# A change to a kernel

A Trainium2 kernel in raw Bass. Each change is traced through the code before it is run; then its result is given, and at the end why.

## The inputs

From the reference program:

~~~python
D_MODEL = 1024
BATCH = 1
SEQ = 512
DEPTH = 1
CHUNK = 64
N_MEM = 256
HEAD_DIM = 64
D_MIX = D_MODEL
FOX_HEADS = D_MIX // 2 // HEAD_DIM
CHK_HEADS = D_MIX // 2 // HEAD_DIM
D_FOX = FOX_HEADS * HEAD_DIM
D_CHK = CHK_HEADS * HEAD_DIM
LEFT_CHUNKS = 8
BAND = (LEFT_CHUNKS + 1) * CHUNK
MAX_REL = 128
N_REL = 2 * MAX_REL + 1
Q_BLOCK = 128
MEM_HEADS = 4
MEM_HEAD_DIM = D_MODEL // MEM_HEADS
D_FF = 4 * D_MODEL
EPS = 1e-6
D_IN = 3 * D_FOX + FOX_HEADS + 3 * D_CHK
D_MIX_2 = D_MODEL
ATT_HEADS = 8
ATT_KV_HEADS = 2
ATT_HEAD_DIM = 64
WINDOW = 128
ATT_BLOCK = 128
GLA_HEADS = 4
GLA_DK = 64
GLA_DV = 128
GLA_GATE_RANK = 16
GLA_TAU = 16.0
GLA_CHUNK = 64
PEER_HEADS = 8
PEER_QDIM = 256
N_KEYS = 128
N_EXPERTS = N_KEYS * N_KEYS
PEER_TOPK = 16
PEER_BLOCK = 128
NORM_EPS = 1e-6
ATT_Q_W = ATT_HEADS * ATT_HEAD_DIM
ATT_KV_W = ATT_KV_HEADS * ATT_HEAD_DIM
GLA_QK_W = GLA_HEADS * GLA_DK
GLA_V_W = GLA_HEADS * GLA_DV
IN_WIDTH = sum(IN_SIZES)
_drawn_inputs = setup_inputs
def setup_inputs(seed=0):
    out = dict(first_inputs(seed))
    for name, value in second_inputs(seed + 1).items():
        if name != "x":
            out[name + "_2"] = value
    return out
def setup_inputs(seed=0):
    import zlib
    import numpy as np
    out = dict(_drawn_inputs(seed))
    spreads = {}
    factors = {'b_ada_2': 6.126,
     'norm1_w_2': 8.0,
     'attn_sinks_2': 8.0,
     'gla_gate_bias_2': 8.0,
     'gla_norm_w_2': 8.0,
     'norm2_w_2': 8.0,
     'peer_wq_2': 7.655,
     'peer_subkeys_2': 7.643,
     'peer_u_2': 8.0,
     'peer_v_2': 7.606,
     'final_norm_w_2': 2.736}
    for name, (base, spread) in spreads.items():
        noise = np.random.default_rng([zlib.crc32(name.encode()), seed]).standard_normal(out[name].shape)
        drawn = base * np.exp(spread * noise) if base else spread * noise
        out[name] = __import__('jax').numpy.asarray(drawn.astype(out[name].dtype))
    for name, factor in factors.items():
        out[name] = (out[name] * factor).astype(out[name].dtype)
    return out
~~~

## The kernel

This version passes the check below. Parts that the changes do not touch are left out, as marked.

~~~python
from contextlib import ExitStack
import numpy as np
import concourse.bass as bass
from concourse import mybir
F32 = mybir.dt.float32
F32R = mybir.dt.float32r
BF16 = mybir.dt.bfloat16
U32 = mybir.dt.uint32
ALU = mybir.AluOpType
ACT = mybir.ActivationFunctionType
AX = mybir.AxisListType
P = 128
TOK = 512
NB = TOK // P
D = 1024
KT = D // P
COLS = 512
# ... lines 18 to 25 left out
MEM = 256
MB = MEM // P
MEM_HEADS = 4
MEM_HD = D // MEM_HEADS
FF_T = 4 * D // P // 2
# ... lines 31 to 37 left out
TOPK = 16
SLOTS = PEER_HEADS * TOPK
N_KEYS = 128
CAND_PARTS = [(0, 1, 16), (1, 1, 8), (2, 2, 5), (4, 4, 3), (8, 8, 1)]
CAND = sum(na * nb for _, na, nb in CAND_PARTS)
assert all(any(a0 <= a < a0 + na and TOPK // (a + 1) <= nb for a0, na, nb in CAND_PARTS) for a in range(TOPK))
RING = 8
TURNS = SLOTS // RING
QUARTERS = 4
CHUNKS = 2 * QUARTERS
SHARED = range(1, RING, 2)
W_SLOTS = 3
C_IN, C_OUT, C_MK, C_MV, C_MQ, C_MO, C_FF1, C_FF2, C_IN2, C_OUT2, C_END = (
    0, 12, 16, 20, 24, 28, 32, 40, 64, 74, 76)
G_IN, G_OUT, G_MK, G_MV, G_MQ, G_MO, G_FF1, G_FF2, G_IN2, G_OUT2 = (
    0, 24, 32, 40, 44, 52, 60, 76, 108, 130)
# ... lines 54 to 60 stand in the diff
    return G_OUT2 + LATE.index(event)
(N_MIX, N_Y, N_MEM, N_MEMPRE, N_MEMY, N_FF, N_ATT2, N_PEER) = range(8)
NORMED = [N_MEMPRE, N_FF, N_ATT2, N_PEER]
SCALED = [N_MIX, N_Y, N_MEMPRE, N_MEMY, N_FF, N_ATT2]
STATS = {N_MIX: 0, N_Y: 4, N_MEM: 12, N_MEMPRE: 14, N_FF: 18, N_ATT2: 22, N_PEER: 26}
# ... lines 66 to 75 left out
    return "swa", (u - U_SWA) // NB, u % NB, (P if u % NB == 0 else 2 * P)
def build(nc, A, out):
    ctx = ExitStack()
    with ctx:
        def sb(name, shape, dt=F32):
# ... lines 81 to 87 stand in the diff
            with ExitStack() as inner:
                return [inner.enter_context(nc.sbuf_tensor(name, shape, dt)) for name, shape, dt in shapes]
        HTH, = below(("h_T_high", [P, KT, TOK], F32R))
        HT = sb("h_T", [P, KT, TOK])
        HTL, = below(("h_T_low", [P, KT, TOK], F32R))
        GATE = sb("gate_rows", [P, 2, D])
        levelmask = sb("level_masks", [P, 8, P])
        FINROW = sb("final_gain_row", [P, D])
        WS, = below(("weights_split", [P, W_SLOTS, KT * COLS], F32R))
        W = sb("weights", [P, W_SLOTS, KT * COLS])
        _, WFL, WFH = below(("mixer_parts", [P, 14848], F32), ("w_forget_low", [P, KT * 72], F32R),
                            ("w_forget_high", [P, KT * 72], F32R))
        FHH, FHL = below(("hidden_high", [P, FF_T, TOK], F32R), ("hidden_low", [P, FF_T, TOK], F32R))
        AREA = sb("area", [P, 16384])
        SCR = sb("scratch", [P, 4096])
        GROW = sb("gain_row", [P, D])
        NWROW = sb("gla_norm_row", [P, COLS])
        ident = sb("ident", [P, P])
# ... lines 106 to 108 left out
        onesb = sb("ones_bf", [P, COLS], BF16)
# ... lines 110 to 129 left out
        def area(lo, n, **dims):
            v = AREA[:, lo:lo + n]
            return v.rearrange("p (a b) -> p a b", **dims) if dims else v
        fqT, fkT, cqT, ckT = (area(2048 * i, 2048, b=TOK) for i in range(4))
        wf = area(14848, KT * 72)
        fv, cv = area(8192, 2048, b=COLS), area(10240, 2048, b=COLS)
# ... lines 136 to 139 left out
        relb = area(13824, 2048, b=COLS)
        MX, memT = area(0, 2048, b=D), area(2048, 2048, b=MEM)
        mkT, mv, mqT = area(4096, 2048, b=MEM), area(6144, 2048, b=D), area(8192, 4096, b=TOK)
        aqT, akT, av = area(0, 2048, b=TOK), area(2048, 512), area(2560, 512, b=P)
        gqT, gkT = area(3072, 1024, b=TOK), area(4096, 1024, b=TOK)
        gv, gg = area(5120, 2048, b=COLS), area(7168, 2048, b=COLS)
        decay = area(9216, 1024, b=TOK)
        attd = area(10240, 2048, b=COLS)
        atto = area(12288, 3072, b=COLS)
# ... lines 149 to 154 stand in the diff
                               for lo, n in ((0, 2048), (2048, 1024), (3072, 1024)))
        score_bank = [bank[i] for i in (0, 1, 2, 7)]
        ada = SCR[:, 0:3072].rearrange("p (a b) -> p a b", b=D)
        crow = SCR[:, 3072:4096]
        diag = SCR[:, 0:2048].rearrange("p (a b) -> p a b", b=D)
        fade = SCR[:, 0:2048].rearrange("p (a j t) -> p a j t", a=2, j=2)
        masked = SCR[:, 2048:4096].rearrange("p (a b) -> p a b", b=COLS)
        gq2 = HT[:, 0:4, :].rearrange("p (a j) t -> p a j t", a=2)
        gk2 = HT[:, 4:8, :].rearrange("p (a j) t -> p a j t", a=2)
        def scr(lo, n, dt=None, **dims):
            v = SCR[:, lo:lo + n]
            v = v.bitcast(dt) if dt else v
            return v.rearrange("p (a b) -> p a b", **dims) if dims else v
        topv, topi = scr(0, 256, b=TOPK), scr(256, 256, U32, b=TOPK)
        topf, bestv = scr(512, 64, b=TOPK), scr(576, 128, b=TOPK)
# ... lines 170 to 176 stand in the diff
        onehot = [t[:, 0:TOPK * CAND].rearrange("p (k c) -> p k c", c=CAND)
                  for t in (levelmask[:].rearrange("p a b -> p (a b)"), SCR[:, 2048:3072])]
        acc = SCR[:, 3072:4096]
        wdiag = GROW[:, 0:P * len(SHARED)].rearrange("p (a b) -> p a b", b=P)
        x_landed = [sem(f"x_landed{b}") for b in range(NB)]
        consts_landed, c_landed, rows_landed = map(sem, ("consts_landed", "c_landed", "rows_landed"))
        row1_landed, row2_landed, row3_landed, mem_landed, sub_landed = map(sem, ("row1_landed", "row2_landed", "row3_landed", "mem_landed", "sub_landed"))
        w_landed = [sem(f"w_landed{i}") for i in range(W_SLOTS)]
        ada_landed = [sem(f"ada_landed{i}") for i in range(3)]
        rel_landed = [sem(f"rel_landed{i}") for i in range(4)]
        row_landed = [sem(f"row_landed{i}") for i in range(RING)]
        out_landed = sem("out_landed")
        w_used, ada_used, masks_ready, c_ready = map(sem, ("w_used", "ada_used", "masks_ready", "c_ready"))
        w_split_v, w_split, f_split, ident_ready, level_ready = map(sem, ("w_split_v", "w_split", "f_split", "ident_ready", "level_ready"))
        rstd_ready = sem("rstd_ready")
        scaled, squared, ff_added = map(sem, ("scaled", "squared", "ff_added"))
        ss_ready, xn_ready, tp_done, ht_ready = map(sem, ("ss_ready", "xn_ready", "tp_done", "ht_ready"))
        proj_done, proj_out = sem("proj_done"), sem("proj_out")
        post_ready, x_ready = sem("post_ready"), sem("x_ready")
        f_done, f_log = map(sem, ("f_done", "f_log"))
        diag_ready, gate_done, gate_ready = map(sem, ("diag_ready", "gate_done", "gate_ready"))
        head_ready, sc_done, mx_ready, p_ready = map(sem, ("head_ready", "sc_done", "mx_ready", "p_ready"))
        pt_done, pt_ready, pv_done, y_done = map(sem, ("pt_done", "pt_ready", "pv_done", "y_done"))
        z_done, z_log, decay_ready = map(sem, ("z_done", "z_log", "decay_ready"))
        fade_in, fade_out, gq_ready, gk_ready = map(sem, ("fade_in", "fade_out", "gq_ready", "gk_ready"))
# ... lines 202 to 211 stand in the diff
        act_step, dve_step, pool_step = sem("act_step"), sem("dve_step"), sem("pool_step")
        block = ctx.enter_context(nc.Block())
        chunks = [A["w_in"][i] for i in range(12)]
        for name in ("w_out", "w_mk", "w_mv", "w_mq", "w_mo"):
            chunks += [A[name][i] for i in range(4)]
# ... lines 217 to 232 left out
        def used(c):
            if ends[c]:
                return proj_done, sum(ends[:c + 1])
            return w_used, ends[:c + 1].count(0)
        @block.sync
        def _(sp):
# ... lines 239 to 248 left out
            for c in range(C_END):
                if c >= W_SLOTS:
                    sp.wait_ge(*used(c - W_SLOTS))
                width = chunks[c].shape[-1]
                sp.dma_start(W[:, c % W_SLOTS, 0:width], chunks[c]).then_inc(w_landed[c % W_SLOTS], 16)
# ... lines 254 to 264 left out
                if c == C_OUT + 2:
                    for h in range(HEADS):
# ... lines 267 to 270 left out
                        sp.dma_start(relb[:, h % 4, :], bass.AP(A["rel"].tensor, h * REL_W, [[1, P], [1, TOK]])).then_inc(rel_landed[h % 4], 16)
# ... lines 272 to 279 left out
            sp.wait_ge(proj_done, G_OUT2)
            sp.dma_start(subT, A["subkeys"]).then_inc(sub_landed, 16)
# ... lines 282 to 284 left out
            sp.dma_start(wq[:, 0, :], A["w_pq"][0]).then_inc(wq_landed, 16)
            sp.wait_ge(go_ready, NB)
            for i in range(1, 4):
                sp.dma_start(wq[:, i, :], A["w_pq"][i]).then_inc(wq_landed, 16)
            for b in range(NB):
                sp.wait_ge(fin_ready, b + 1)
                sp.dma_start(out[b], XN[:, b, :]).then_inc(out_landed, 16)
            sp.wait_ge(out_landed, 16 * NB)
        @block.gpsimd
        def _(pool):
            steps = [0]
            def link(ins):
                steps[0] += 1
                ins.then_inc(pool_step, 1)
                pool.wait_ge(pool_step, steps[0])
# ... lines 300 to 306 left out
            pool.affine_select(ident[:], ident[:], [[-1, P]], ALU.not_equal, 1.0, 0, 1).then_inc(ident_ready, 1)
# ... lines 308 to 329 left out
            pool.wait_ge(proj_done, G_OUT2)
# ... lines 331 to 340 left out
            def keys(l):
# ... lines 342 to 344 left out
                pool.tensor_tensor(gk2[:, l % 2], gkT, fade[:, l % 2], ALU.mult).then_inc(gk_ready, 1)
# ... lines 346 to 348 left out
            for l in range(7):
                for b in range(NB):
# ... lines 351 to 354 left out
                    pool.tensor_tensor(attd[:, b, :], attd[:, b, :], masked[:, n % 4, :], ALU.add).then_inc(ga_added, 1)
# ... lines 356 to 359 left out
            for b in range(NB):
                for table in range(2):
                    src = A["peer_v"] if table else A["peer_u"]
                    for r in range(SLOTS):
                        k, turn = r % RING, TURNS * (2 * b + table) + r // RING
                        if table == 0 and r % (SLOTS // QUARTERS) == 0:
                            pool.wait_ge(expert_ready, QUARTERS * b + r // (SLOTS // QUARTERS) + 1)
                        if turn == 0 and k % 4 == 0:
                            pool.wait_ge(proj_done, late("out", NB - 1, k // 4) + 1)
                        pool.wait_ge(slot_free[k], turn + 1)
                        index = bass.IndirectOffsetOnAxis(ap=expert[:, b % 2, r:r + 1], axis=0)
                        pool.indirect_dma_start(ring[k], None, src, index).then_inc(row_landed[k], 16)
        @block.scalar
        def _(act):
            steps = [0]
            def link(ins):
                steps[0] += 1
                ins.then_inc(act_step, 1)
                act.wait_ge(act_step, steps[0])
            def root(i, width):
                act.activation(ssq[:, i:i + 1], ssq[:, i:i + 1], ACT.Sqrt, scale=1.0 / width, bias=epsc[:]).then_inc(ss_ready, 1)
            def normed(n, b):
                i = STATS[n] + b
                act.wait_ge(rstd_ready, NB * NORMED.index(n) + b + 1)
                act.activation(XN[:, b, :], X[:, b, :], ACT.Copy, scale=rstd[:, i:i + 1]).then_inc(xn_ready, 1)
# ... lines 385 to 405 left out
            def evac(g, dst, rows=P, width=COLS, scale=1.0, lo=0):
                act.wait_ge(proj_done, g + 1)
                src = bank[g % 4][0:rows, lo:lo + width]
                act.activation(dst, src, ACT.Copy, scale=scale).then_inc(proj_out, 1)
            def evac_post(s, first, following):
                for half in range(2):
                    for b in range(NB):
                        g = first + NB * half + b
                        to, t = XN[:, b, half * COLS:(half + 1) * COLS], psq[:, s, b, half:half + 1]
                        if s == 2:
                            act.wait_ge(ff_added, NB * half + b + 1)
                            act.activation(bank[NB * half + b][:], to, ACT.Square, accum_out=t).then_inc(proj_out, 1)
                        else:
                            src = bank[g % 4][:]
                            act.wait_ge(proj_done, g + 1)
                            link(act.copy(to, src))
                            act.activation(src, src, ACT.Square, accum_out=t).then_inc(proj_out, 1)
                        if half == 1:
                            act.wait_ge(proj_out, g + 1)
                            link(act.activation(t, t, ACT.Identity, bias=psq[:, s, b, 0:1]))
                            act.activation(t, t, ACT.Sqrt, scale=1.0 / D, bias=epsc[:]).then_inc(post_ready, 1)
# ... lines 427 to 435 left out
            def attention(lo, hi):
                for u in range(lo, hi + 4):
# ... lines 438 to 444 left out
                    if u < hi:
                        kind, h, b, n = unit(u)
# ... lines 447 to 452 left out
                        act.activation(prob[:, u % 4, 0:n], src, ACT.Exp, bias=nmax[:, u:u + 1],
                                       accum_out=rsum[:, u:u + 1]).then_inc(p_ready, 1)
# ... lines 455 to 481 left out
            for b in range(NB):
                for half in range(2):
                    i = STATS[N_Y] + 2 * b + half
                    link(act.activation(HT[:, 2 * b + half, :], XN[:, b, half * COLS:(half + 1) * COLS], ACT.Square,
                                        accum_out=ssq[:, i:i + 1]))
                    root(i, D // 2)
            act.wait_ge(mem_landed, 16)
            for b in range(MB):
                i = STATS[N_MEM] + b
                link(act.activation(AREA[:, 2048 + D * b:2048 + D * (b + 1)], MX[:, b, :], ACT.Square,
                                    accum_out=ssq[:, i:i + 1]))
# ... lines 493 to 495 left out
            for k in range(KT):
                act.wait_ge(tp_done, KT * N_MEM + k + 1)
                act.activation(memT[:, k, :], bank[4 + k % 4][:, 0:MEM], ACT.Copy,
                               scale=gcol[:, GC_MEMKV, k:k + 1]).then_inc(ht_ready, 1)
# ... lines 500 to 516 left out
            for r in range(2):
                for j in range(FF_T):
                    g = G_FF1 + G_ROUND * r + j
                    act.wait_ge(proj_done, g + 1)
                    link(act.activation(bank[g % 4][:], bank[g % 4][:], ACT.Relu))
                    act.activation(bank[g % 4][:], bank[g % 4][:], ACT.Square).then_inc(squared, 1)
                if r == 0:
                    for i in range(2 * NB):
                        act.wait_ge(proj_done, G_FF2 + i + 1)
                        act.copy(XN[:, i % NB, (i // NB) * COLS:(i // NB + 1) * COLS], bank[i][:]).then_inc(proj_out, 1)
# ... lines 527 to 536 left out
            for j in range(2):
                evac(g + 11 + j, gkT[:, j, :])
            evac(g + 13, glrT, rows=GLA_RANK)
# ... lines 540 to 543 left out
            link(act.activation(fade[:, 0], fade[:, 0], ACT.Exp, scale=-1.0))
            act.activation(fade[:, 0], fade[:, 0], ACT.Ln, bias=1.0).then_inc(z_log, 1)
            for b in range(NB):
                evac(g + 14 + b, gv[:, b, :])
            for b in range(NB):
                act.wait_ge(proj_done, g + 18 + b + 1)
                act.activation(gg[:, b, :], bank[(g + 18 + b) % 4][:], ACT.Silu).then_inc(proj_out, 1)
            for i in range(4):
                act.wait_ge(gate_done, i + 1)
                act.copy(GATE[:, i // 2, (i % 2) * COLS:(i % 2 + 1) * COLS], bank[4 + i][:]).then_inc(gate_ready, 1)
            attention(U_SWA, U_END)
            for l in range(len(GLA_HALVES)):
                act.wait_ge(fade_in, l + 1)
                act.activation(fade[:, l % 2], fade[:, l % 2], ACT.Exp, scale=-1.0 / GLA_TAU).then_inc(fade_out, 1)
# ... lines 558 to 562 left out
            for b in range(NB):
                act.wait_ge(go_done, b + 1)
                act.activation(masked[:, b, :], bank[4 + b][:], ACT.Square).then_inc(go_sq, 1)
                act.wait_ge(go_ss, b + 1)
                act.activation(ssy[:, b, :], ssy[:, b, :], ACT.Sqrt, scale=1.0 / GLA_DV, bias=epsc[:]).then_inc(go_rms, 1)
            def evac_late(kind, b):
                for i in range(16 if kind == "query" else 2):
                    g = late(kind, b, i)
# ... lines 571 to 582 stand in the diff
                            k = 4 * i + j
                            ins = act.activation(HT[:, k, b * P:(b + 1) * P], bank[g % 4][:, j * P:(j + 1) * P], ACT.Identity,
                                                 scale=scol[:, 1, k:k + 1], bias=mod[:, 24 + k:25 + k])
                        ins.then_inc(proj_out, 1)
# ... lines 587 to 593 stand in the diff
            def gelus(b):
                act.wait_ge(hid_ready, b + 1)
                act.activation(hid, hid, ACT.Gelu).then_inc(hid_gelu, 1)
            def final_squares(b):
                act.wait_ge(fin_x, b + 1)
                i = 30 + b
                link(act.activation(XN[:, b, :], X[:, b, :], ACT.Square, accum_out=ssq[:, i:i + 1]))
                act.activation(ssq[:, i:i + 1], ssq[:, i:i + 1], ACT.Sqrt, scale=1.0 / D, bias=epsc[:]).then_inc(fin_rms, 1)
            for kind, b in (("mixed", 0), ("mixed", 1), ("out", 0), ("mixed", 2), ("mixed", 3)):
                evac_late(kind, b)
            squares(N_PEER, 0)
            normed(N_PEER, 0)
            evac_late("out", 1)
            evac_late("turn", 0)
# ... lines 608 to 614 stand in the diff
            evac_queries(1)
            exponentials(0)
            for b in range(NB):
                gelus(b)
                act.wait_ge(wgt_ready, b + 1)
                base = TURNS * (2 * b + 1)
                with act.Fori(0, TURNS) as it:
                    for i, k in enumerate(SHARED):
                        act.wait_ge(slot_free[k], it + (base + 1))
                        act.activation(wdiag[:, i, :], ident[:], ACT.Copy,
                                       scale=wgt[:, bass.ds(it * RING + k, 1)]).then_inc(wdiag_ready, 1)
# ... lines 626 to 635 left out
        def _(pe):
            def transposes(n, src, blocks):
                for k in range(KT):
# ... lines 639 to 641 left out
                    for b in range(blocks):
                        ins = pe.transpose(bank[4 + j % 4][:, b * P:(b + 1) * P], src[:, b, k * P:(k + 1) * P], ident[:])
                    ins.then_inc(tp_done, 1)
            def begin(g, at=None):
                if g >= 4:
                    pe.wait_ge(proj_out, g - 3)
                return bank[g % 4 if at is None else at]
# ... lines 649 to 658 left out
            def tile_T(c, g, x, lo, m, width, wait=None):
                w, ps = arrived(c), begin(g)
                for k in range(KT):
                    if wait is not None:
# ... lines 663 to 665 left out
                ins.then_inc(proj_done, 1)
            def tiles_T(c, g, x, n, width, wait=None):
                for j in range(n):
                    tile_T(c + j // 2, g + j, x, j % 2 * P, P, width, wait if j == 0 else None)
            def tiles_tok(c, g, x, blocks, by_block=False):
                order = [(half, b) for half in range(2) for b in range(blocks)]
                for half, b in sorted(order, key=lambda hb: hb[1]) if by_block else order:
                    w = arrived(c + half)
                    ps = begin(g + b) if half == 0 else bank[(g + b) % 4]
# ... lines 675 to 677 left out
                    if half == 1:
                        ins.then_inc(proj_done, 1)
# ... lines 680 to 687 left out
            def attention(lo, hi):
                def scores(u):
                    kind, h, b, n = unit(u)
                    ps = score_bank[u % 4][:, 0:n]
# ... lines 692 to 712 left out
                def turn(u):
                    n = unit(u)[3]
                    pe.wait_ge(p_ready, u + 1)
                    if u - 2 >= lo:
                        pe.wait_ge(pt_ready, u - 1)
                    for j in range(n // P):
                        ins = pe.transpose(bank[3 + u % 2][:, j * P:(j + 1) * P], prob[:, u % 4, j * P:(j + 1) * P], ident[:])
                    ins.then_inc(pt_done, 1)
                def mix(u):
                    kind, h, b, n = unit(u)
# ... lines 723 to 758 left out
            pe.wait_ge(proj_out, G_OUT)
# ... lines 760 to 772 left out
            for j in range(8):
                w, ps = plain_half(C_MK + j // 2), begin(G_MK + j)[:, 0:MEM]
# ... lines 775 to 779 left out
                ins.then_inc(proj_done, 1)
            for i in range(4):
                w, half = plain_half(C_MV + i), i % 2
                for b in range(MB):
                    g = G_MV + MB * (i // 2) + b
                    ps = begin(g) if half == 0 else bank[g % 4]
# ... lines 786 to 788 left out
                    if half == 1:
                        ins.then_inc(proj_done, 1)
# ... lines 791 to 795 left out
            pe.wait_ge(proj_out, G_MO)
# ... lines 797 to 804 left out
            for r in range(2):
                tiles_T(C_FF1 + C_ROUND * r, G_FF1 + G_ROUND * r, h, FF_T, TOK, wait=None if r else KT * N_FF)
                first = G_FF2 + G_ROUND * r
                pe.wait_ge(proj_out, first)
                for n in range(2):
# ... lines 810 to 812 left out
                    for i, b in order:
# ... lines 814 to 821 left out
                        if i == 3:
                            ins.then_inc(proj_done, 1)
# ... lines 824 to 830 left out
            for b in range(NB):
                w, ps = arrived(c + 2), begin(g + 5 + b)
# ... lines 833 to 835 left out
                ins.then_inc(proj_done, 1)
            tiles_T(c + 3, g + 9, h, 4, TOK)
            tile_T(c + 5, g + 13, h, 0, GLA_RANK, TOK)
            pe.wait_ge(proj_out, g + 14)
# ... lines 840 to 843 left out
            pe.wait_ge(proj_out, G_OUT2)
# ... lines 845 to 851 left out
            def pair(k, q, ki, qi, h):
# ... lines 853 to 855 left out
            for n in range(8 * NB):
# ... lines 857 to 865 left out
                for h in range(GLA_HEADS):
                    k, q = pair(kk, qq, b, b, h)
                    ins = pe.matmul(bank[2 * (n % 4) + h % 2][:, (h // 2) * P:(h // 2 + 1) * P], k, q, start=True, stop=True)
                ins.then_inc(ga_done, 1)
            for i, (ki, qi) in enumerate([(0, 1), (2, 3), (0, 2), (0, 3), (1, 2), (1, 3)]):
# ... lines 871 to 877 left out
                for h in range(GLA_HEADS):
                    k, q = pair(gk2[:, (l - 1) % 2], gq2[:, (l - 1) % 2], ki, qi, h)
# ... lines 880 to 884 left out
            for b in range(NB):
                for h in range(GLA_HEADS):
                    for j in range(b + 1):
                        a = attd[:, b, :] if j == b else atto[:, pairs[j, b], :]
                        at = 2 * (h % 2) + h // 2
# ... lines 890 to 905 stand in the diff
                    for i, k in enumerate(SHARED):
                        pe.wait_ge(wdiag_ready, n * len(SHARED) + (len(SHARED) * TURNS * b + i + 1))
                        pe.wait_ge(row_landed[k], n * 16 + 16 * (base + 1))
                        for half in range(2):
                            ins = pe.matmul(bank[half][:], wdiag[:, i, :], ring[k][:, half * COLS:(half + 1) * COLS],
                                            start=(first and i == 0), stop=(last and i == len(SHARED) - 1))
# ... lines 912 to 919 stand in the diff
                g = late(kind, b, i)
                if (kind, b, i) == ("turn", 2, 0):
                    pe.wait_ge(proj_out, g)
                    add_rows(0)
                    pe.wait_ge(fin_x, 1)
                if kind == "mixed":
                    pe.wait_ge(go_ready, b + 1)
                    ps = begin(g)
                    for j in range(4):
                        ins = pe.transpose(ps[:, j * P:(j + 1) * P], XN[:, b, (4 * i + j) * P:(4 * i + j + 1) * P], ident[:])
                    ins.then_inc(proj_done, 1)
                elif kind == "out":
                    pe.wait_ge(proj_out, late("mixed", b, 1) + 1)
                    plain_tok(C_OUT2 + i, HT, b, begin(g)[:]).then_inc(proj_done, 1)
                elif kind == "turn":
                    pe.wait_ge(xn_ready, BLOCKS[N_PEER] + b + 1)
                    ps = begin(g)
# ... lines 937 to 943 stand in the diff
                    for k in range(KT):
# ... lines 945 to 962 stand in the diff
            def link(ins):
                steps[0] += 1
                ins.then_inc(dve_step, 1)
                dve.wait_ge(dve_step, steps[0])
# ... lines 967 to 970 left out
            def normed(n):
                for b in range(NB):
# ... lines 973 to 975 left out
                    dve.tensor_scalar(XN[:, b, :], X[:, b, :], rstd[:, i:i + 1], None, ALU.mult).then_inc(xn_ready, 1)
# ... lines 977 to 982 left out
            def split_T(n, scale=None):
                for k in range(KT):
# ... lines 985 to 988 left out
                    if scale is None:
                        ins = dve.tensor_tensor(low, src, high.bitcast(F32), ALU.subtract)
                    else:
                        ins = dve.scalar_tensor_tensor(out=low, in0=src, scalar=scale[:, k:k + 1], in1=high.bitcast(F32),
                                                       op0=ALU.mult, op1=ALU.subtract)
                    ins.then_inc(ht_ready, 1)
            def add_rounds(n, b):
                to = XN[:, b, n * COLS:(n + 1) * COLS]
                dve.wait_ge(proj_done, G_FF2 + G_ROUND + NB * n + b + 1)
                dve.tensor_tensor(to, to, bank[NB * n + b][:], ALU.add).then_inc(ff_added, 1)
            def add_post(s, landed, value, following):
                dve.wait_ge(landed, value)
                for b in range(NB):
# ... lines 1002 to 1007 left out
                    dve.tensor_tensor(X[:, b, :], X[:, b, :], XN[:, b, :], ALU.add).then_inc(x_ready, 1)
# ... lines 1009 to 1011 left out
            def head_decays(h):
                dve.tensor_scalar(cposh[h % 2][0:72, :], cpos[0:72, :], headsel[0:72, h:h + 1], None, ALU.mult)
                dve.tensor_scalar(cnegh[h % 2][0:72, :], cneg[0:72, :], headsel[0:72, h:h + 1], None, ALU.mult).then_inc(head_ready, 1)
            def attention(lo, hi):
                for u in range(lo, hi + 4):
                    if u < hi:
                        kind, h, b, n = unit(u)
                        dve.wait_ge(sc_done, u + 1)
                        src, mx = score_bank[u % 4][:, 0:n], nmax[:, u:u + 1]
                        if kind == "chk":
# ... lines 1022 to 1026 left out
                            link(dve.tensor_tensor_reduce(out=biased[:, u % 2, 0:n], in0=src, in1=relb[:, h % 4, n - 1::-1],
                                                          scale=1.0, scalar=-3e38, op0=ALU.add, op1=ALU.max, accum_out=mx))
                            dve.tensor_scalar(mx, mx, -1.0, None, ALU.mult).then_inc(mx_ready, 1)
                        elif kind == "swa":
                            link(dve.tensor_reduce(mx, src, AX.X, ALU.max))
                            dve.tensor_scalar(mx, mx, sinks[:, h:h + 1], -1.0, ALU.max, ALU.mult).then_inc(mx_ready, 1)
# ... lines 1033 to 1037 left out
                    if v >= lo:
                        kind, h, b, n = unit(v)
# ... lines 1040 to 1046 left out
                        dve.tensor_scalar(XN[:, b, at:at + w], bank[5 + v % 2][:, 0:w], rinv[:, v:v + 1], None,
                                          ALU.mult).then_inc(y_done, 1)
# ... lines 1049 to 1051 left out
            for r in range(48):
                dve.wait_ge(ada_landed[r % 3], 16 * (r // 3 + 1))
                dve.tensor_tensor_reduce(out=ada[:, r % 3, :], in0=ada[:, r % 3, :], in1=crow, scale=1.0, scalar=0.0,
                                         op0=ALU.mult, op1=ALU.add, accum_out=mod[:, r:r + 1]).then_inc(ada_used, 1)
# ... lines 1056 to 1090 left out
            for b in range(MB):
# ... lines 1092 to 1094 left out
                dve.tensor_scalar(MX[:, b, :], MX[:, b, :], rstd[:, i:i + 1], None, ALU.mult).then_inc(xn_ready, 1)
# ... lines 1096 to 1104 left out
            for i in range(2 * C_ROUND):
                r, j = i // C_ROUND, i % C_ROUND
                if j < FF_T // 2:
                    for t in (2 * j, 2 * j + 1):
# ... lines 1109 to 1111 left out
                        dve.tensor_tensor(FHL[:, t, :], src, FHH[:, t, :].bitcast(F32), ALU.subtract).then_inc(proj_out, 1)
# ... lines 1113 to 1123 left out
            for j in range(2):
                dve.tensor_tensor_scan(fade[:, 0, j, :], fade[:, 1, 0, :], decay[:, j, :], 0.0, ALU.mult, ALU.add).then_inc(decay_ready, 1)
# ... lines 1126 to 1133 left out
            for b in range(NB):
                dve.wait_ge(proj_out, G_IN2 + 18 + b + 1)
                dve.tensor_tensor(gg[:, b, :], gg[:, b, :], NWROW[:], ALU.mult).then_inc(gg_ready, 1)
            attention(U_SWA, U_END)
            def fading(l):
# ... lines 1139 to 1146 left out
                dve.scalar_tensor_tensor(out=f, in0=f, scalar=-1.0, in1=f, op0=ALU.mult, op1=ALU.max).then_inc(fade_in, 1)
            def queries(l):
# ... lines 1149 to 1151 left out
                dve.tensor_tensor(gq2[:, l % 2], gqT, fade[:, l % 2], ALU.mult).then_inc(gq_ready, 1)
# ... lines 1153 to 1174 left out
            for b in range(NB):
                dve.wait_ge(go_sq, b + 1)
                dve.tensor_reduce(ssy[:, b, :], masked[:, b, :].rearrange("p (h e) -> p h e", h=GLA_HEADS), AX.X, ALU.add).then_inc(go_ss, 1)
# ... lines 1178 to 1184 left out
            def add_mixed(b):
                dve.wait_ge(proj_out, late("out", b, 1) + 1)
                link(dve.tensor_tensor(XN[:, b, :], XN[:, b, :], GATE[:, 0, :], ALU.mult))
                dve.tensor_tensor(X[:, b, :], X[:, b, :], XN[:, b, :], ALU.add).then_inc(x_ready, 1)
# ... lines 1189 to 1191 left out
            def best_half(vals, pos, src, rest, n):
                for i in range(n):
                    ins = dve.max(vals[:, i, 0:8], src(i))
                link(ins)
                for i in range(n):
                    dve.max_index(pos[:, i, 0:8], vals[:, i, 0:8], src(i))
                    ins = dve.match_replace(rest[:, i, :], vals[:, i, 0:8], src(i), -3e38)
                return ins
# ... lines 1200 to 1206 left out
            def sums(dst, first, second):
                off = 0
                for a0, na, nb in CAND_PARTS:
                    for h in range(2) if na > 1 else (slice(0, 2),):
                        if na > 1:
                            shape = [P, na, nb]
                            to = dst[:, h, off:off + na * nb].rearrange("p (a b) -> p a b", b=nb)
                            ins = dve.tensor_tensor(to, first[:, h, a0:a0 + na, None].broadcast_to(shape),
                                                    second[:, h, None, 0:nb].broadcast_to(shape), ALU.add)
                        else:
                            ins = dve.tensor_tensor(dst[:, :, off:off + nb], second[:, :, 0:nb],
                                                    first[:, :, a0:a0 + 1].broadcast_to([P, 2, nb]), ALU.add)
                    off += na * nb
                return ins
            halves_v = topv.rearrange("p (h s) k -> p s h k", s=2)
            halves_i = topf.rearrange("p (h s) k -> p s h k", s=2)
            def pick(b, q, step):
# ... lines 1224 to 1230 stand in the diff
                elif step == 2:
                    sums(cand, halves_v[:, 0, hs], halves_v[:, 1, hs])
                    link(dve.tensor_copy(topf, topi[:, ls, :]))
                    link(dve.tensor_scalar(halves_i[:, 0], halves_i[:, 0], float(N_KEYS), None, ALU.mult))
                    link(sums(cande, halves_i[:, 0], halves_i[:, 1]))
                    link(best_half(bestv[:, hs, :], bestp, lambda i: cand[:, i, :], candl, 2))
                    link(other_half(bestv[:, hs, :], bestp, candl, 2))
                    link(dve.tensor_copy(bestf, bestp))
                else:
# ... lines 1240 to 1244 left out
                    for i in range(2):
                        ins = dve.tensor_tensor(onehot[i], onehot[i], cande[:, i, None, :].broadcast_to(shape), ALU.mult)
                    link(ins)
                    for i in range(2):
                        ins = dve.tensor_reduce(eid[:, i, :], onehot[i], AX.X, ALU.add)
                    link(ins)
                    dve.tensor_copy(expert[:, b % 2, 2 * TOPK * q:2 * TOPK * (q + 1)].rearrange("p (h k) -> p h k", k=TOPK),
                                    eid).then_inc(expert_ready, 1)
# ... lines 1253 to 1267 stand in the diff
                link(dve.reciprocal(ginv, gsum))
                dve.tensor_tensor(gates, gates, ginv[:, :, None].broadcast_to([P, PEER_HEADS, TOPK]), ALU.mult)
                if b > 0:
                    dve.wait_ge(fin_x, b)
                link(dve.memset(acc, 0.0))
            def weights(b):
                dve.wait_ge(hid_gelu, b + 1)
                dve.tensor_tensor(wgt, hid, gates.rearrange("p h k -> p (h k)"), ALU.mult).then_inc(wgt_ready, 1)
                dve.wait_ge(wgt_ready, b + 1)
            def weighted(b, t):
                base = TURNS * (2 * b + 1)
                mine = [k for k in range(RING) if k not in SHARED]
                for i, k in enumerate(mine):
                    dve.wait_ge(row_landed[k], t * 16 + 16 * (base + 1))
                    dve.wait_ge(slot_free[mine[i - 1]], t + (base + (2 if i else 1)))
                    dve.scalar_tensor_tensor(out=acc, in0=ring[k], scalar=wgt[:, bass.ds(t * RING + k, 1)],
                                             in1=acc, op0=ALU.mult, op1=ALU.add).then_inc(slot_free[k], 1)
            def add_experts(b):
                for k in (RING - 1, RING - 2):
                    dve.wait_ge(slot_free[k], TURNS * 2 * (b + 1) + 1)
                for half in range(2):
                    s = slice(half * COLS, (half + 1) * COLS)
                    ins = dve.tensor_tensor(acc[:, s], acc[:, s], bank[half][:], ALU.add)
                link(ins)
                link(dve.tensor_tensor(acc, acc, GATE[:, 1, :], ALU.mult))
                dve.tensor_tensor(X[:, b, :], X[:, b, :], acc, ALU.add).then_inc(fin_x, 1)
            def final_norm(b):
# ... lines 1295 to 1297 left out
                dve.scalar_tensor_tensor(out=XN[:, b, :], in0=X[:, b, :], scalar=rstd[:, 30 + b:31 + b], in1=FINROW[:],
                                         op0=ALU.mult, op1=ALU.mult).then_inc(fin_ready, 1)
            dve.wait_ge(claimed, 1)
            for k in range(RING):
                dve.sem_inc(slot_free[k], 1)
# ... lines 1303 to 1309 stand in the diff
                            if i < 4 * (QUARTERS - 1):
                                pick(0, i // 4 + 1, i % 4)
                    if c == CHUNKS - 1:
                        prepare(b)
                    hidden(b, c)
                    if b == 1 and c in (1, 2):
# ... lines 1316 to 1321 stand in the diff
                    for t in range(TURNS):
                        weighted(b, t)
                        pick(b + 1, t // 4, t % 4)
                        if b == 0 and t in (4, 8):
                            add_mixed(1 + t // 4)
                else:
                    with dve.Fori(0, TURNS) as it:
                        weighted(b, it)
                add_experts(b)
            final_norm(NB - 1)
def pack(w, cols=HALF):
    k, n = w.shape
    return w.reshape(k // D, KT, P, n // cols, cols).transpose(3, 0, 2, 1, 4).reshape(-1, P, KT * cols)
def column(v, width=P):
    return v.reshape(-1, width).T
def layouts(i):
# ... lines 1338 to 1340 left out
    a["x"] = i["x"][0].reshape(NB, P, D)
    a["mem"] = i["mem"][0].reshape(MB, P, D).transpose(1, 0, 2)
# ... lines 1343 to 1345 left out
    f = np.zeros((D, 72), np.float32)
# ... lines 1347 to 1389 left out
~~~

## The check

Each version is built for the chip and then run in the instruction-level simulator with its race detector on. The run must end, and the outputs must be finite and agree with the reference within bounds. A version can fail by a data race, a semaphore race, a deadlock, NaN or inf, wrong values, a read of memory that it has not written, or a refusal by the build. The simulator fills memory that was never written with NaN and refuses most reads of bytes that still belong to an earlier tile.

## Change 1, to the kernel above

~~~diff
--- before.py
+++ after.py
@@ -54,7 +54,7 @@
 C_ROUND, G_ROUND = 16, FF_T + 2 * NB
 LATE = [(kind, b, i) for kind, b in (("mixed", 0), ("mixed", 1), ("out", 0), ("mixed", 2), ("mixed", 3), ("out", 1)) for i in range(2)]
 for _b in range(NB):
-    LATE += [("turn", _b, i) for i in range(2)] + [("query", _b, i) for i in range(16)] + [("token", _b, i) for i in range(2)]
+    LATE += [("turn", _b, i) for i in range(2)] + [("query", _b, i) for i in range(16)]
     if _b == 0:
         LATE += [("out", b, i) for i in range(2) for b in (2, 3)]
 def late(*event):
@@ -81,7 +81,8 @@
             return ctx.enter_context(nc.sbuf_tensor(name, shape, dt))
         def sem(name):
             return ctx.enter_context(nc.semaphore(name))
-        bank = [ctx.enter_context(nc.psum_tensor(f"bank{i}", [P, COLS], F32)) for i in range(8)]
+        pair = [ctx.enter_context(nc.psum_tensor(f"bank{2 * i}_{2 * i + 1}", [P, 2 * COLS], F32)) for i in range(4)]
+        bank = [pair[i // 2][:, i % 2 * COLS:(i % 2 + 1) * COLS] for i in range(8)]
         X = sb("x_res", [P, NB, D])
         XN = sb("x_norm", [P, NB, D])
         def below(*shapes):
@@ -149,6 +150,9 @@
         glrT = AREA[0:GLA_RANK, 15360:15872]
         wq = area(0, 16384, b=KT * COLS)
         pqT = W[:, 1, 0:2048].rearrange("p (a b) -> p a b", b=P)
+        pqT3 = area(0, 1024, b=P)
+        def query_T(b, i):
+            return pqT3[:, i - 8, :] if b == NB - 1 and i >= 8 else pqT[:, i, :]
         subT = W[:, 1, 2048:4096].rearrange("p (a b) -> p a b", b=N_KEYS)
         left = NWROW[:].rearrange("p (a b) -> p a b", b=N_KEYS)
         prob, probT, biased = (SCR[:, lo:lo + n].rearrange("p (a b) -> p a b", b=COLS)
@@ -170,7 +174,7 @@
         bestp, bestf, eid = scr(704, 32, U32, b=TOPK), scr(736, 32, b=TOPK), scr(768, 32, b=TOPK)
         gates, expert = scr(800, 128, b=TOPK), scr(928, 256, U32, b=SLOTS)
         hid, wgt = scr(1184, 128), scr(1312, 128)
-        hslot, gsum, ginv = scr(1440, 8), scr(1448, 8), scr(1456, 8)
+        gsum, ginv = scr(1448, 8), scr(1456, 8)
         iota = scr(1480, CAND)
         cand, candl, cande = (scr(1536 + 2 * CAND * i, 2 * CAND, b=CAND) for i in range(3))
         ring = [W[:, 2 - 2 * (k // 4), D * (k % 4):D * (k % 4 + 1)] for k in range(RING)]
@@ -202,10 +206,10 @@
         ga_done, ga_masked, ga_added, ga_out = map(sem, ("ga_done", "ga_masked", "ga_added", "ga_out"))
         go_done, go_sq, go_ss, go_rms, go_ready = map(sem, ("go_done", "go_sq", "go_ss", "go_rms", "go_ready"))
         gg_ready = sem("gg_ready")
-        wq_landed, sub_done, top_done = map(sem, ("wq_landed", "sub_done", "top_done"))
+        wq_landed, sub_done, top_done, token_ready = map(sem, ("wq_landed", "sub_done", "top_done", "token_ready"))
         gate_in, gate_exp, expert_ready, claimed = map(sem, ("gate_in", "gate_exp", "expert_ready", "claimed"))
         slot_free = [sem(f"slot_free{i}") for i in range(RING)]
-        hid_copied, hid_ready, hid_gelu, wgt_ready = map(sem, ("hid_copied", "hid_ready", "hid_gelu", "wgt_ready"))
+        hid_ready, hid_gelu, wgt_ready = map(sem, ("hid_ready", "hid_gelu", "wgt_ready"))
         wdiag_ready = sem("wdiag_ready")
         fin_x, fin_rms, fin_ready = map(sem, ("fin_x", "fin_rms", "fin_ready"))
         eps_ready = sem("eps_ready")
@@ -571,12 +575,12 @@
                     half = slice(i * COLS, (i + 1) * COLS)
                     if kind == "mixed":
                         evac(g, HT[:, 4 * i:4 * i + 4, b * P:(b + 1) * P])
-                    elif kind in ("out", "token"):
+                    elif kind == "out":
                         evac(g, XN[:, b, half])
                     elif kind == "query":
-                        if b > 0 and i % 4 == 0:
+                        if b > 0 and i % 4 == 0 and query_T(b, i).tensor is pqT.tensor:
                             act.wait_ge(sub_done, QUARTERS * (b - 1) + i // 4 + 1)
-                        evac(g, pqT[:, i, :], width=P)
+                        evac(g, query_T(b, i), width=P)
                     else:
                         act.wait_ge(proj_done, g + 1)
                         for j in range(4):
@@ -587,7 +591,6 @@
             def evac_queries(b):
                 evac_late("turn", b)
                 evac_late("query", b)
-                evac_late("token", b)
             def exponentials(b):
                 act.wait_ge(gate_in, b + 1)
                 act.activation(gates, gates, ACT.Exp).then_inc(gate_exp, 1)
@@ -608,7 +611,6 @@
             squares(N_PEER, 1)
             normed(N_PEER, 1)
             evac_late("query", 0)
-            evac_late("token", 0)
             for i in range(2):
                 for b in (2, 3):
                     evac(late("out", b, i), XN[:, b, i * COLS:(i + 1) * COLS])
@@ -890,16 +892,19 @@
                         ins = pe.matmul(bank[4 + b][:, h * P:(h + 1) * P], a[:, at * P:(at + 1) * P],
                                         gv[:, j, h * GLA_DV:(h + 1) * GLA_DV], start=(j == 0), stop=(j == b))
                 ins.then_inc(go_done, 1)
-            def key_scores(b):
+            def key_scores(b, q):
                 pe.wait_ge(sub_landed, 16)
-                for q in range(QUARTERS):
-                    pe.wait_ge(proj_out, late("query", b, 4 * q + 3) + 1)
-                    if b > 0:
-                        pe.wait_ge(top_done, QUARTERS * (b - 1) + q + 1)
-                    for s in range(4):
-                        ins = pe.matmul(bank[4 + q][:, s * P:(s + 1) * P], pqT[:, 4 * q + s, :], subT[:, 4 * q + s, :],
-                                        start=True, stop=True)
-                    ins.then_inc(sub_done, 1)
+                pe.wait_ge(proj_out, late("query", b, 4 * q + 3) + 1)
+                if QUARTERS * b + q >= 2:
+                    pe.wait_ge(top_done, QUARTERS * b + q - 1)
+                for s in range(4):
+                    ins = pe.matmul(bank[6 + q % 2][:, s * P:(s + 1) * P], query_T(b, 4 * q + s), subT[:, 4 * q + s, :],
+                                    start=True, stop=True)
+                ins.then_inc(sub_done, 1)
+            def token_rows(b):
+                for k in range(KT):
+                    ins = pe.transpose(bank[4 + k // 4][:, k % 4 * P:(k % 4 + 1) * P], HT[:, k, b * P:(b + 1) * P], ident[:])
+                ins.then_inc(token_ready, 1)
             def add_rows(b):
                 base = TURNS * (2 * b + 1)
                 def turn(n, first, last):
@@ -912,8 +917,16 @@
                         ins.then_inc(slot_free[k], 1)
                 if b > 0:
                     pe.wait_ge(fin_x, b)
+                if b + 1 < NB:
+                    pe.wait_ge(wgt_ready, b + 1)
+                    token_rows(b + 1)
                 turn(0, True, False)
-                with pe.Fori(1, TURNS - 1) as it:
+                with pe.Fori(1, TURNS // 2) as it:
+                    turn(it, False, False)
+                if b + 1 < NB:
+                    key_scores(b + 1, 2)
+                    key_scores(b + 1, 3)
+                with pe.Fori(TURNS // 2, TURNS - 1) as it:
                     turn(it, False, False)
                 turn(TURNS - 1, False, True)
             for kind, b, i in LATE:
@@ -937,7 +950,7 @@
                     for j in range(4):
                         ins = pe.transpose(ps[:, j * P:(j + 1) * P], XN[:, b, (4 * i + j) * P:(4 * i + j + 1) * P], ident[:])
                     ins.then_inc(proj_done, 1)
-                elif kind == "query":
+                else:
                     pe.wait_ge(wq_landed, 64)
                     pe.wait_ge(proj_out, late("turn", b, 1) + 1)
                     ps = begin(g)
@@ -945,18 +958,20 @@
                         at = k * COLS + (i % 4) * P
                         ins = pe.matmul(ps[:, 0:P], wq[:, i // 4, at:at + P], HT[:, k, b * P:(b + 1) * P], start=(k == 0), stop=(k == KT - 1))
                     ins.then_inc(proj_done, 1)
-                else:
-                    ps = begin(g)
-                    for j in range(4):
-                        ins = pe.transpose(ps[:, j * P:(j + 1) * P], HT[:, 4 * i + j, b * P:(b + 1) * P], ident[:])
-                    ins.then_inc(proj_done, 1)
-                    if i == 1 and b < 3:
-                        key_scores(b)
+                    if i == 15 and b < NB - 1:
+                        key_scores(b, 0)
+                        key_scores(b, 1)
+                    if i == 15 and b == 0:
+                        token_rows(0)
+                if (kind, b, i) == ("out", NB - 1, 1):
+                    key_scores(0, 2)
+                    key_scores(0, 3)
             pe.wait_ge(proj_out, G_OUT2 + len(LATE))
             for b in range(1, NB):
+                if b == 2:
+                    key_scores(3, 0)
+                    key_scores(3, 1)
                 add_rows(b)
-                if b == 1:
-                    key_scores(3)
         @block.vector
         def _(dve):
             steps = [0]
@@ -1224,7 +1239,7 @@
                 ls, hs = slice(4 * q, 4 * q + 4), slice(2 * q, 2 * q + 2)
                 if step == 0:
                     dve.wait_ge(sub_done, QUARTERS * b + q + 1)
-                    link(best_half(topv[:, ls, :], topi[:, ls, :], lambda i: bank[4 + q][:, i * P:(i + 1) * P], left, 4))
+                    link(best_half(topv[:, ls, :], topi[:, ls, :], lambda i: bank[6 + q % 2][:, i * P:(i + 1) * P], left, 4))
                 elif step == 1:
                     other_half(topv[:, ls, :], topi[:, ls, :], left, 4).then_inc(top_done, 1)
                     dve.wait_ge(top_done, QUARTERS * b + q + 1)
@@ -1253,15 +1268,11 @@
                     if q == QUARTERS - 1:
                         dve.tensor_tensor(gates, bestv, bestv[:, :, 0:1].broadcast_to([P, PEER_HEADS, TOPK]), ALU.subtract).then_inc(gate_in, 1)
             def hidden(b, c):
-                base = TURNS * 2 * b + 2 * c
-                with dve.Fori(0, 2) as it:
-                    for k in range(RING):
-                        dve.wait_ge(row_landed[k], it * 16 + 16 * (base + 1))
-                        dve.tensor_tensor_reduce(out=ring[k], in0=ring[k], in1=XN[:, b, :], scale=1.0, scalar=0.0,
-                                                 op0=ALU.mult, op1=ALU.add, accum_out=hslot[:, k:k + 1]).then_inc(slot_free[k], 1)
-                    dve.wait_ge(slot_free[RING - 1], it + (base + 2))
-                    dve.tensor_copy(hid[:, bass.ds(it * RING + 2 * RING * c, RING)], hslot).then_inc(hid_copied, 1)
-                    dve.wait_ge(hid_copied, it + (TURNS * b + 2 * c + 1))
+                for r in range(2 * RING * c, 2 * RING * (c + 1)):
+                    k, turn = r % RING, TURNS * 2 * b + r // RING
+                    dve.wait_ge(row_landed[k], 16 * (turn + 1))
+                    dve.tensor_tensor_reduce(out=ring[k], in0=ring[k], in1=pair[2][:], scale=1.0, scalar=0.0,
+                                             op0=ALU.mult, op1=ALU.add, accum_out=hid[:, r:r + 1]).then_inc(slot_free[k], 1)
             def prepare(b):
                 dve.wait_ge(gate_exp, b + 1)
                 link(dve.tensor_reduce(gsum, gates, AX.X, ALU.add))
@@ -1303,7 +1314,7 @@
             for step in range(4):
                 pick(0, 0, step)
             for b in range(NB):
-                dve.wait_ge(proj_out, late("token", b, 1) + 1)
+                dve.wait_ge(token_ready, b + 1)
                 for c in range(CHUNKS):
                     if b == 0:
                         for i in range(4) if c == 0 else range(2 * c + 2, 2 * c + 4):
@@ -1316,6 +1327,7 @@
                         reciprocal_root(N_PEER, c + 1)
                     if b > 0 and c == 0:
                         final_norm(b - 1)
+                dve.wait_ge(slot_free[RING - 1], TURNS * (2 * b + 1) + 1)
                 dve.sem_inc(hid_ready, 1)
                 weights(b)
                 if b + 1 < NB:
~~~

### Trace

1. The hunks, in order.
- `LATE` loses the `token` groups.
- `bank` becomes halves of four `pair` tensors of [128, 1024] fp32.
- `pqT3` is AREA columns 0 to 1024. `query_T` sends block 3, tiles 8 to 15, there.
- `hslot` and `hid_copied` go, and `token_ready` is added.
- ScalarE: token evacuations are removed, and the `sub_done` wait is skipped for `pqT3` tiles.
- TensorE: `key_scores(b, q)` writes `bank[6 + q % 2]`, and `token_rows` writes banks 4 and 5. Both are called from `add_rows` and the `LATE` loop.
- VectorE: `pick` reads bank 6 or 7, and `hidden` reads `pair[2]` and writes `hid` directly. It waits on `token_ready` and on `slot_free[7]`.

2. Space and operands. Four tensors of 4096 bytes a partition make 16384 bytes, all eight banks. Each matmul and transpose output is a 128 or 512 column slice inside one half. `tensor_tensor_reduce` takes `ring[k]` from SBUF and `pair[2][:]` from PSUM. The Trainium skill, "PSUM — Partial Sum Buffer", allows VectorE one tensor input from PSUM. "Advanced Engine Details and Errata" says one instruction may read several banks on trn2. The operands are legal.

3. The name `pair`. The TensorE body holds `def pair(k, q, ki, qi, h):`, local to that function. `token_rows` uses `bank`, and VectorE's `hidden` resolves to the outer list. No clash arises.

4. TensorE order. Query 15 of block 0 is followed by scores (0,0), (0,1) and `token_rows(0)`. The four `out` groups follow, then (0,2), (0,3). Block 1's turn and queries follow, then (1,0), (1,1). At `("turn", 2, 0)`, `add_rows(0)` issues `token_rows(1)`, (1,2), (1,3). Block 2's queries end with (2,0), (2,1), and block 3's queries come next. `add_rows(1)` issues (2,2), (2,3). Then come (3,0), (3,1), `add_rows(2)` with (3,2), (3,3), and `add_rows(3)`. So `sub_done` counts n = 4b+q in order, 0 to 15, matching `dve.wait_ge(sub_done, QUARTERS * b + q + 1)`.

5. Reuse of banks 6 and 7. For n = 2 the wait is `top_done >= 1`, raised in step 1 of pick (0,0) after the linked step 0 read bank 6. For n = 9 it is 8, the pick n = 7 on bank 7. For n = 15 it is 14, the pick n = 13 on bank 7. Each write follows the previous read of its bank.

6. `pqT` overwrites. Block 1, tile 4j, waits `sub_done >= j+1`, all issued by TensorE before block 1's turn. Block 2 waits 5 to 8, all issued within `add_rows(0)`, before block 2's turn. Block 3 tiles 0 and 4 wait 9 and 10, which are (2,0) and (2,1), issued before block 3's queries. Tiles 8 to 15 would need (2,2) and (2,3), which come after `pe.wait_ge(proj_out, G_OUT2 + len(LATE))`. Those tiles go to `pqT3`, whose tensor is AREA and not W, so the wait is skipped and no cycle forms. (2,2) and (2,3) still find block 2's tiles 8 to 15 in `pqT`.

7. Does `pqT3` clobber `wq`? `wq[:, 0, :]` is AREA 0 to 4096, read by queries with `i // 4 == 0`. The last readers are block 3's tiles 0 to 3. `evac` of tile 8 waits `proj_done >= g + 1` for its own group. The Trainium skill, "TensorE: Matmul & The Clock Gate", states that matmuls complete in program order, so those reads are done. No query follows block 3. (3,2) and (3,3) read tiles 8 to 15 under `query_T` after `proj_out >= late("query", 3, 4q+3) + 1`. The aliasing is closed.

8. `token_rows`. The old code transposed HT into banks and copied it to XN, so `pair[2]` holds the same 1024 values, with k = 0 at column 0 and k = 7 at column 896. HT block b is covered by `pe.wait_ge(proj_out, late("turn", b, 1) + 1)` in that block's queries, which precede the call for b = 0, 1, 2, 3. Earlier use of banks 4 and 5 by the GLA output lies behind `pe.wait_ge(go_ready, b + 1)`, which reaches 4 at `("mixed", 3)`. The lines raising `go_ready` are left out. `token_rows(b + 1)` waits `wgt_ready >= b + 1`, which VectorE raises after the new `slot_free[7]` wait.

9. That wait's value. `slot_free[7]` starts at 1 and gains 16 per table. After `hidden` of block 0 it is 17, and `TURNS * 1 + 1` = 17. Block 1 gives 49, block 3 gives 113. Can another increment meet it? Slot 7 is in `SHARED`, and TensorE's next increment needs `wdiag_ready`, which needs `wgt_ready`, raised later. Only the reduce with r = 127 meets it. VectorE's queue is strict FIFO, and `link` on a last instruction relies on the same thing, so `hid` and the bank reads are complete before `hid_ready`.

10. Writes to `hid`. Block b+1's reduces follow `weights(b)`, which waits `hid_gelu` and its own `wgt_ready`. Columns r = 0 to 127 are each written once. `row_landed` waits run 16, 32, up to 256 for block 0 and start at 528 for block 1, as before.

11. Can block 0 lock up? `hidden(0, 0)` needs `token_ready >= 1`, which TensorE gives after (0,1) without any `top_done` wait. It also needs gathers, and GpSimd waits `proj_done` for `late("out", 3, 0)` and `late("out", 3, 1)`, both issued before (0,2). (0,2) needs pick (0,0), which is done before the loop. (0,3) needs `top_done >= 2` from pick (0,1) at c = 0. VectorE asks for `sub_done >= 3` at c = 1 and 4 at c = 3. Each is reachable.

12. Can the weighted phase lock up? In block b, picks of b+1 run quarter q at t = 4q to 4q+3. (b+1,2) is issued after TensorE's turn 7 and needs step 1 of quarter 0, at t = 1. (b+1,3) needs t = 5. VectorE needs (b+1,2) at t = 8, after `weighted(b, 8)`, whose rows for even slots need GpSimd past turn 7 and into turn 8. Row r = 65 waits `slot_free[1]` from TensorE's turn 7, which comes before the scores. `weighted(b, 8)` needs slots 0, 2, 4 and 6 of turn 8, and the odd slots between them need only turn 7. No cycle there. (1,0) needs `top_done >= 3`, given at c = 2 of block 0. (2,0) and (2,1) need 7 and 8, given at t = 9 and 13 of block 0, before `fin_x >= 1`. (3,0) and (3,1) need 11 and 12, given during `add_rows(1)`, and VectorE wants them only at t = 0 and t = 4 of block 2.

13. Removed blocks. The token evacuation overwrote XN and carried only `proj_done` waits. `final_squares(b)` writes XN after `fin_x`, downstream of the turn's reads. `add_rows(b)` for b ≥ 1 still follows the full `proj_out` wait before using banks 0 and 1. `begin` and `late` both derive from the shortened `LATE`. ScalarE's calls for blocks 2 and 3 are in left-out lines.

14. Weighing. No printed line yields a race, a cycle or a wrong index. The riskiest new access is `token_rows(b + 1)` overwriting banks 4 and 5 under `hidden`'s reads, closed by `pe.wait_ge(wgt_ready, b + 1)` behind the `slot_free[7]` wait. Next is `pqT3` over `wq`, closed by `act.wait_ge(proj_done, g + 1)`. The forecast is a pass.

Verdict before the run: it passes the check (chance of passing: 77 in 100).

### Result

The version passed the check. It also gave the right result on a Trainium2 chip.

## Why change 1 passed

A near version read memory that it had not written, or went out of bounds:

~~~text
RuntimeError: Attempt to read data for psum tensor bank_pair2 (id: 3) accessed memory that's potentially conflicting with
  - bank4 (line 86, 
~~~

From that version to this one:

~~~diff
--- before.py
+++ after.py
@@ -82,7 +82,6 @@
         def sem(name):
             return ctx.enter_context(nc.semaphore(name))
-        with ExitStack() as inner:
-            pair = [inner.enter_context(nc.psum_tensor(f"bank_pair{i}", [P, D], F32)) for i in range(4)]
-        bank = [ctx.enter_context(nc.psum_tensor(f"bank{i}", [P, COLS], F32)) for i in range(8)]
+        pair = [ctx.enter_context(nc.psum_tensor(f"bank{2 * i}_{2 * i + 1}", [P, 2 * COLS], F32)) for i in range(4)]
+        bank = [pair[i // 2][:, i % 2 * COLS:(i % 2 + 1) * COLS] for i in range(8)]
         X = sb("x_res", [P, NB, D])
         XN = sb("x_norm", [P, NB, D])
~~~

The change is most exposed where `hidden` reads `in1=pair[2][:]`, 1024 fp32 columns that `token_rows` wrote through `bank[4 + k // 4]`. The rule comes from the message and the check: the simulator refuses most reads under one tensor's name of bytes that belong to another tensor.

The near version allocated `bank_pair{i}` in an inner `ExitStack`, released them, and then allocated eight separate `bank{i}` tensors over the space. The transposes wrote under `bank4`, and the read came under `bank_pair2`. That is the pair the message names; the reading instruction is not named and is likely the reduce in `hidden`. Here `bank = [pair[i // 2][:, i % 2 * COLS:(i % 2 + 1) * COLS] for i in range(8)]` makes banks 4 and 5 views of `pair[2]`, so writer and reader share one tensor. On a chip the near version would likely have read the same bytes (not run).

Ordering is held by `dve.wait_ge(token_ready, b + 1)` before the reads. The overwrite for the next block is held by `pe.wait_ge(wgt_ready, b + 1)`, raised only after the `slot_free[RING - 1]` wait (17, 49, 81, 113). `pqT3` over `wq` is held by `act.wait_ge(proj_done, g + 1)` and in-order matmul completion.

The trace in hindsight. The forecast was right. Steps 5 to 9 and 12 decided it. Three details are false, none of them decisive. Step 6 says the scores behind waits 5 to 8 are all issued within `add_rows(0)`: 5 and 6 are (1,0) and (1,1), issued after block 1's query 15 as step 4 says, and only 7 and 8 come from `add_rows(0)`. Step 12 says `top_done >= 3` is given at c = 2 of block 0: `range(2 * c + 2, 2 * c + 4)` runs i = 5, which is step 1 of pick (0,2), at c = 1. Step 2 allows only 128 or 512 columns for an output, but `begin(G_MK + j)[:, 0:MEM]` has 256, still inside one bank. Steps 1, 2 and 8 treated `bank` as halves of `pair` but never named the shared tensor as what keeps the `pair[2]` read from refusal. Step 8 cited `go_ready` reaching 4 at `("mixed", 3)` and said the lines raising it are left out. Step 13 rested on left-out ScalarE calls for blocks 2 and 3. Step 9 took completion order on VectorE from queue order and `link`, an inference. The pass in the simulator and the correct chip run settle these doubts, and the two-bank PSUM read of step 2, for this kernel.

To carry over. When a change reads several PSUM banks as one wide operand, check that the wide tensor and the single banks are views of one allocation, so the bytes are written under the name that reads them. Then find the wait that holds the next overwrite of those banks behind the last read.
